# Transformer layer: gated linear and differential attention, routed experts, gated embedding

A Trainium2 kernel in Tile, and a series of changes to it. Each change is traced through the code, then its result is given.

The kernel streams weights through `wst` tiles, splits fp32 operands into high and low parts, and accumulates projections in the four `psa` banks while two lanes of generators (`back` and `side`) issue the attention work between units. Transposes, scores and other short-lived products use the four `psb` banks, which share the tag `pb`. The wrappers `V`, `A`, `E`, `Y` and `Q` keep the instructions of one engine in program order while `on` is true; waits between engines come from the reads and writes recorded for each tile. At the end, `down` and `scatter` finish the last experts while `gate` accumulates a projection into `pg`, using the parts that `turn` prepares. The closing loop over `pieces` applies the sigmoid, multiplies by `ple`, adds to `xh` and sums squares into `sso`; `scaled` and `finished` then normalise four blocks of 128 rows by 512 columns into `outs`.

## The inputs

The reference program's inputs, by name, type and shape:

~~~text
x: float32 [1, 256, 1024]
p: float32 [1, 1, 256, 256]
positions: int32 [1, 256]
attn_norm: float32 [1, 1024]
w_in: float32 [1, 1024, 5136]
w_a2: float32 [1, 16, 256]
b_a: float32 [1, 256]
gla_norm: float32 [1, 128]
lambda_q1: float32 [1, 64]
lambda_k1: float32 [1, 64]
lambda_q2: float32 [1, 64]
lambda_k2: float32 [1, 64]
diff_subln: float32 [1, 128]
w_branch_a: float32 [1, 512, 1024]
w_branch_b: float32 [1, 512, 1024]
w_out: float32 [1, 1024, 1024]
ffn_norm: float32 [1, 1024]
w_router_group: float32 [1, 1024, 4]
b_router_group: float32 [1, 4]
w_router_expert: float32 [1, 1024, 32]
b_router_expert: float32 [1, 32]
w_gate: float32 [1, 32, 1024, 256]
w_up: float32 [1, 32, 1024, 256]
w_down: float32 [1, 32, 256, 1024]
w_ple: float32 [1, 256, 1024]
ple_norm: float32 [1, 1024]
w_ple_gate: float32 [1, 1024, 1024]
final_norm: float32 [1024]
~~~

## The kernel

This version passes the check below. Parts that the changes do not touch are left out, as marked.

~~~python
from contextlib import ExitStack
import numpy as np
import concourse.bass as bass
import concourse.tile as tile
from concourse import mybir
from concourse.masks import make_identity
from concourse._compat import with_exitstack
F32 = mybir.dt.float32
F32R = mybir.dt.float32r
BF16 = mybir.dt.bfloat16
I32 = mybir.dt.int32
U32 = mybir.dt.uint32
AF = mybir.ActivationFunctionType
ALU = mybir.AluOpType
AX = mybir.AxisListType
PSUM = bass.MemoryType.PSUM
P = 128
T = 256
NT = T // P
D = 1024
KC = D // P
EPS = 1e-6
LAMBDA_INIT = 0.2
NEG = -3.0e38
NE = 32
CAP = 32
NQ = NE // 4
FE = 256
NSLOT = 22
NFREE = NSLOT - 11
EVERY = 3
LATE = 2
WARM = 4, 4, 2, 1, 2, 2, 2
LAG = 7
DUM1, DUM2, DUM3 = 2, 3, 0
C_GQK, C_GV, C_GR, C_AL = 0, 512, 1024, 1536
C_DQ, C_DK, C_DV, C_GA, C_GB = 1552, 2064, 2576, 3088, 4112
class Ordered:
    def __init__(self, tc, engine):
        self.tc, self.engine, self.on = tc, engine, True
    def __getattr__(self, name):
        def call(*args, **kwargs):
            ins = getattr(self.engine, name)(*args, **kwargs)
            return self.tc.keep_in_program_order(ins) if self.on else ins
        return call
# ... lines 46 to 52 left out
):
# ... lines 54 to 57 left out
    cst = ctx.enter_context(tc.tile_pool(name="cst", bufs=1))
    slots = ctx.enter_context(tc.tile_pool(name="slots", bufs=1))
    psa = ctx.enter_context(tc.tile_pool(name="psa", bufs=4, space=PSUM))
    psb = ctx.enter_context(tc.tile_pool(name="psb", bufs=4, space=PSUM))
    stage = ExitStack()
    wst = stage.enter_context(tc.tile_pool(name="wst", bufs=3))
    def slot(k, shape, dtype, name):
        return slots.tile([P] + shape, dtype, tag=f"S{k}", name=name)
    def acc_bank(name):
        return psa.tile([P, 512], F32, tag="pa", name=name)
    def bank(name):
        return psb.tile([P, 512], F32, tag="pb", name=name)
    V, A, E, Y, Q = (Ordered(tc, e) for e in (nc.vector, nc.scalar, nc.tensor, nc.sync, nc.gpsimd))
    def col(t, a):
        return a[:, t:t + 1]
    xh = cst.tile([P, NT, D], F32, name="xh")
# ... lines 74 to 88 left out
    wr = cst.tile([P, KC, 40], F32, name="wr")
    brt = cst.tile([P, 40], F32, name="brt")
    warm = cst.tile([P, 1], F32, name="warm")
# ... lines 92 to 97 left out
    ident = cst.tile([P, P], F32, name="ident")
    make_identity(nc, ident)
    halfpi = cst.tile([P, 1], F32, name="halfpi")
# ... lines 101 to 111 left out
    ind = cst.tile([P, 2], F32, name="ind")
# ... lines 113 to 118 left out
    cmask = cst.tile([P, P], F32, name="cmask")
    Q.memset(cmask, 0.0)
    Q.affine_select(cmask, cmask, pattern=[[-1, P]], compare_op=ALU.is_ge, fill=NEG, base=0, channel_multiplier=1)
    iota = cst.tile([P, NE], F32, name="iota")
    Q.iota(iota, pattern=[[1, NE]], base=0, channel_multiplier=0, allow_small_or_imprecise_dtypes=True)
    def rsqrt_steps(y, ss, scale):
        n = y.shape[-1]
        v = cst.tile([P, 8], F32, tag="rs_v", name="rs_v", bufs=2)[:, 0:n]
        a = cst.tile([P, 8], F32, tag="rs_a", name="rs_a", bufs=2)[:, 0:n]
# ... lines 128 to 140 left out
    def rsqrt(ss, n, scale, name):
        y = cst.tile([P, n], F32, tag=f"rs_{name}", name=f"{name}_y")
        for _ in rsqrt_steps(y, ss, scale):
            pass
        return y
# ... lines 146 to 154 left out
    def slot_of(i):
        return ring[i] if i < len(ring) else ring2[(i - len(ring)) % len(ring2)]
    halves = []
    def refill(n=1, whole=True):
        for _ in range(n):
            i = next(order, None)
# ... lines 161 to 180 left out
    def split(hi, lo, src, gain):
        if gain is None:
            return (A.activation(hi, src, AF.Copy),
                    V.tensor_tensor(lo, src, hi.bitcast(F32), ALU.subtract))
        return (A.activation(hi, src, AF.Copy, scale=gain),
                V.scalar_tensor_tensor(lo, src, gain, hi.bitcast(F32), ALU.mult, ALU.subtract))
    xT = [slot(i, [KC, T], F32R, f"xT{i}") for i in range(2)]
    sinT = cst.tile([P, NT, 8], F32, name="sinT")
    cosT = cst.tile([P, NT, 8], F32, name="cosT")
    def wait(n):
        for _ in range(n):
            yield 1
    def small_loads():
        yield from wait(6)
        for dst, src in ((wa2, w_a2), (babc, b_a.to_broadcast([P, 256])), (vecs[0:8, :], ffn_norm[0].rearrange("(k p) -> k p", p=P)), (vecs[8:9, :], gla_norm), (vecs[9:10, :], diff_subln),
                         *((lams[:, j, :], l.to_broadcast([P, 64])) for j, l in enumerate((lambda_q1, lambda_k1, lambda_q2, lambda_k2)))):
            yield 1
            Y.dma_start(dst, src)
    def rope_steps():
# ... lines 200 to 207 left out
        MAGIC = 12582912.0
# ... lines 209 to 226 left out
    def x_transposed():
        for q in range(2):
            for t in range(NT):
                xps[q, t] = bank(f"pxT{t}{q}")
                for j in range(4):
                    E.transpose(xps[q, t][:, j * P:(j + 1) * P], xh[:, t, (4 * q + j) * P:(4 * q + j + 1) * P], ident)
    def x_parts(k):
        q, j = k // 4, k % 4
        for t in range(NT):
            split(xT[0][:, k, t * P:(t + 1) * P], xT[1][:, k, t * P:(t + 1) * P], xps[q, t][:, j * P:(j + 1) * P], g_attn[:, k:k + 1])
    scr = cst.tile([P, P], BF16, name="scr")
    ssx = cst.tile([P, NT], F32, name="ssx")
    rstd = []
    ready = []
    def until(what):
        while what not in ready:
            yield 1
    def x_norm():
        yield from wait(4)
        for t in range(NT):
            yield 1
            A.activation(xsq, xh[:, t, :], AF.Square, accum_out=ssx[:, t:t + 1])
        rstd.append(cst.tile([P, NT], F32, name="rstd"))
        yield 1
        yield from rsqrt_steps(rstd[0], ssx, 1.0 / D)
        yield 1
        for t in range(NT):
            A.activation(gqk[t], gqk_acc[t], AF.Copy, scale=col(t, rstd[0]))
        ready.append("rstd")
    units, raws, parts, fill = [], {}, {}, list(range(NFREE))
    back, side = lanes = [[], []]
    def raw_load(i):
        if i < len(units) and i not in raws and i not in parts and i >= state["i"]:
            src, kc, n, name = units[i][0]
            raws[i] = wst.tile([P, kc, n], F32, tag="w_raw", name=f"{name}_r", bufs=4)
            Y.dma_start(raws[i], src.rearrange("(k p) n -> p k n", p=P))
    def part(i):
        if i < len(units) and i not in parts:
            src, kc, n, name = units[i][0]
            if i < KC:
                x_parts(i)
            parts[i] = [wst.tile([P, kc, n], F32R, tag=f"w_{c}", name=f"{name}_{c}") for c in "hl"]
            split(parts[i][0], parts[i][1], raws.pop(i), None)
    def step(n=1, lane=0):
        for _ in range(n):
            gens = lanes[lane]
            while gens:
                try:
                    waits[lane] = next(gens[0]) or 2
                    break
                except StopIteration:
                    gens.pop(0)
    def both(*gens):
        gens = list(gens)
        while gens:
            for g in list(gens):
                try:
                    next(g)
                except StopIteration:
                    gens.remove(g)
            yield 1
# ... lines 288 to 313 left out
    def mm3(acc, a, b, first, last):
        E.matmul(acc, a[0], b[0], start=first, stop=False)
        E.matmul(acc, a[1], b[0], start=False, stop=False)
        E.matmul(acc, a[0], b[1], start=False, stop=last)
    def stream(aT, nk, w, c0, name, done, mk=acc_bank):
        acc = []
        def emit(k):
            def f(ws):
                if k == 0:
                    acc.extend(mk(f"{name}_{t}") for t in range(NT))
                for t in range(NT):
                    mm3(acc[t], [a[:, k, t * P:(t + 1) * P] for a in aT], [w_[:, 0, :] for w_ in ws], k == 0, k == nk - 1)
            return f
        for k in range(nk):
            units.append(((w[k * P:(k + 1) * P, c0:c0 + 512], 1, 512, f"{name}_{k}"), emit(k),
                          (lambda: done(acc)) if k == nk - 1 else None))
    def proj(c0, dst, name, then=None):
        def done(acc):
            for t in range(NT):
                A.activation(dst[t], acc[t], AF.Copy, scale=col(t, rstd[0]))
            if then is not None:
                back.append(then())
        stream(xT, KC, w_in, c0, name, done)
    gq = slot(2, [4, 512], F32, "gq")
    gqk, gv = [gq[:, t, :] for t in range(NT)], [gq[:, 2 + t, :] for t in range(NT)]
    glc = slot(5, [2048], F32, "glc")
    xl = glc[:, 0:512].rearrange("p (t n) -> p t n", t=NT)
    la = glc[:, 512:1024].rearrange("p (t n) -> p t n", t=NT)
# ... lines 342 to 348 left out
    gains = cst.tile([P, 10], F32, name="gains")
    g_ffn, g_gla = gains[:, 0:8], gains[:, 8:9]
    g_diff = cst.tile([P, 1], F32, name="g_diff")
    nlam = cst.tile([P, 1], F32, name="nlam")
    def small_steps():
        pv = bank("pv2")
        E.transpose(pv[:, 0:10], vecs, ident[0:10, 0:10])
        V.tensor_copy(gains, pv[:, 0:10])
        V.tensor_scalar(g_diff, gains[:, 9:10], 1.0 - LAMBDA_INIT, None, ALU.mult)
        V.tensor_tensor(lams[:, 0::2, :], lams[:, 0::2, :], lams[:, 1::2, :], ALU.mult)
        V.tensor_reduce(lsum, lams[:, 0::2, :], AX.X, ALU.add)
        yield 1
        A.activation(lsum, lsum, AF.Exp)
        V.tensor_tensor(nlam, lsum[:, 1:2], lsum[:, 0:1], ALU.subtract)
        V.tensor_scalar(nlam, nlam, LAMBDA_INIT, None, ALU.subtract)
        yield 1
    back.append(both(rope_steps(), x_norm(), small_loads()))
    back.append(small_steps())
    pal = []
    def forget(k0):
        def f(ws):
            if k0 == 0:
                pal.append(acc_bank("pal"))
            for k in range(k0, k0 + 4):
                mm3(pal[0][:, 0:T], [w[:, k - k0, :] for w in ws], [a[:, k, :] for a in xT], k == 0, k == KC - 1)
            if k0:
                V.tensor_copy(alT, pal[0][0:16, 0:T])
        return f
    def log_gate():
        yield from until("rstd")
        for t in range(NT):
            pl = bank(f"pl{t}")
            E.matmul(pl[:, 0:256], alT[:, t * P:(t + 1) * P], wa2, start=True, stop=True)
            V.scalar_tensor_tensor(xl[:, t, :], pl[:, 0:256], col(t, rstd[0]), babc, ALU.mult, ALU.add)
        A.activation(la, xl, AF.Abs)
        A.activation(la, la, AF.Exp, scale=-1.0)
# ... lines 385 to 387 left out
        V.scalar_tensor_tensor(la, xl, 0.0, la, ALU.min, ALU.subtract)
        ready.append("la")
    for k0 in range(0, KC, 4):
        units.append(((w_in[k0 * P:(k0 + 4) * P, C_AL:C_AL + P], 4, P, f"w_al{k0}"), forget(k0),
                      (lambda: side.append(log_gate())) if k0 else None))
    gla = slot(3, [2048], F32, "gla")
    sts = gla[:, 0:1536].rearrange("p (i h j v) -> p i h j v", i=3, h=2, j=2)
    qd = gla[:, 1536:2048].rearrange("p (i n) -> p i n", i=2)
    glb = slot(4, [4, 4, P], F32, "glb")
    osl = slot(6, [4, 4, P], F32, "osl")
    oa, ob = [osl[:, t] for t in range(NT)], [osl[:, 2 + t] for t in range(NT)]
    decT = cst.tile([P, 2, 2 * NT], F32, name="decT")
    states = [None]
    Q.memset(gla[:, 0:1536], 0.0)
    Q.memset(glb[:, 0:2], 0.0)
    attT, qdT = [glb[:, t] for t in range(NT)], []
    ssa = cst.tile([P, NT, 4], F32, name="ssa")
    def gla_steps():
        yield from until("la")
        for t in range(NT):
            pb = bank(f"pb{t}")
            E.matmul(pb[:, 0:256], tri, la[:, t, :], start=True, stop=True)
            E.matmul(pb[:, 256:512], tru, la[:, t, :], start=True, stop=True)
            pd = bank(f"pd{t}")
            for hp in range(2):
                E.matmul(pd[:, 2 * hp:2 * hp + 2], la[:, t, hp * P:(hp + 1) * P], ind, start=True, stop=True)
            A.activation(decT[:, :, 2 * t:2 * t + 2], pd[:, 0:4].rearrange("p (h c) -> p h c", h=2), AF.Exp)
            A.activation(eb[:, 0, :], pb[:, 0:256], AF.Exp)
            A.activation(eb[:, 1, :], pb[:, 0:256], AF.Exp, scale=-1.0)
            A.activation(eb[:, 2, :], pb[:, 256:512], AF.Exp)
            V.scalar_tensor_tensor(qd[:, 0, :], gqk[t][:, 0:256], 0.125, eb[:, 0, :], ALU.mult, ALU.mult)
            V.tensor_tensor(qd[:, 1, :], gqk[t][:, 256:512], eb[:, 1, :], ALU.mult)
            Q.tensor_tensor(ke, gqk[t][:, 256:512], eb[:, 2, :], ALU.mult)
            yield
            pq = bank(f"pq{t}")
            for i in range(2):
                for hp in range(2):
                    E.transpose(pq[:, (2 * i + hp) * P:(2 * i + hp + 1) * P], qd[:, i, hp * P:(hp + 1) * P], ident)
            qkT = glb[:, 2 + t].rearrange("p (a b) c -> p a b c", a=2)
            V.tensor_copy(glb[:, 2 + t], pq.rearrange("p (a c) -> p a c", a=4))
            qdT.append(qkT)
            yield
            for j in range(2):
                pa = bank(f"pa{t}{j}")
                r = slice(64 * j, 64 * j + 64)
                for hp in range(2):
                    E.matmul(pa[:, hp * P:(hp + 1) * P], qkT[r, 1, hp, :], qkT[r, 0, hp, :], start=True, stop=True)
                V.copy_predicated(attT[t][:, j::2, :], gmask.bitcast(I32), pa[:, 0:256].rearrange("p (h c) -> p h c", h=2))
            yield 1
            for c in range(2 if t < NT - 1 else 1):
                rc = slice(64 * c, 64 * c + 64)
                pu = bank(f"pu{t}{c}")
                for h in range(4):
                    E.matmul(pu[64 * (h % 2):64 * (h % 2) + 64, (h // 2) * P:(h // 2 + 1) * P],
                                     ke[rc, h * 64:(h + 1) * 64], gv[t][rc, h * P:(h + 1) * P], start=True, stop=True)
                st = sts[:, 2 * t + c]
                for j in range(2):
                    r = slice(64 * j, 64 * j + 64)
                    for hp in range(2):
                        src = pu[r, hp * P:(hp + 1) * P]
                        if states[-1] is None:
                            V.tensor_copy(st[r, hp, j, :], src)
                        else:
                            V.scalar_tensor_tensor(st[r, hp, j, :], states[-1][r, hp, j, :],
                                                           decT[r, hp, 2 * t + c:2 * t + c + 1], src, ALU.mult, ALU.add)
                states.append(st)
            yield
        for t in range(NT):
            po = bank(f"po{t}")
            cs = [c for c in range(2) if states[2 * t + c] is not None]
            def intra(h, c=None):
                r = slice(0, P) if c is None else slice(64 * c, 64 * c + 64)
                E.matmul(po[r, h * P:(h + 1) * P], attT[t][:, h, r], gv[t][:, h * P:(h + 1) * P], start=h == 0,
                                 stop=h == 3 and c not in cs)
            for h in range(3):
                intra(h)
            for c in range(2):
                intra(3, c)
            for c in cs:
                for hp in range(2):
                    E.matmul(po[64 * c:64 * c + 64, hp * 256:(hp + 1) * 256], qdT[t][:, 0, hp, 64 * c:64 * c + 64],
                                     states[2 * t + c][:, hp].rearrange("p j v -> p (j v)"), start=False, stop=hp == 1)
            for h in range(4):
                A.activation(scr, po[:, h * P:(h + 1) * P], AF.Square, accum_out=ssa[:, t, h:h + 1])
            V.tensor_copy(oa[t].rearrange("p h v -> p (h v)"), po)
            yield 1
        fill.append(0)
    proj(C_GV, gv, "gv", gla_steps)
    dqk_s = slot(7, [NT, 2, 8, 64], F32, "dqk")
    dqk = [dqk_s[:, t] for t in range(NT)]
    dvs = slot(8, [4, 512], F32, "dvs")
    dv, sr = [dvs[:, t] for t in range(NT)], [dvs[:, 2 + t] for t in range(NT)]
    ssb = cst.tile([P, NT, 4], F32, name="ssb")
    def rotate():
        for t in range(NT):
            x1 = dqk[t].rearrange("p a h d -> p (a h) d")[:, :, 0:8]
            x2 = dqk[t].rearrange("p a h d -> p (a h) d")[:, :, 8:16]
            cb = cosT[:, t, :].unsqueeze(1).to_broadcast([P, 16, 8])
            sbc = sinT[:, t, :].unsqueeze(1).to_broadcast([P, 16, 8])
            rt = [rts[:, i] for i in range(4)]
            Q.tensor_tensor(rt[0], x1, cb, ALU.mult)
# ... lines 489 to 491 left out
            Q.tensor_tensor(x1, rt[0], rt[1], ALU.subtract)
            Q.tensor_tensor(x2, rt[2], rt[3], ALU.add)
        return diff_steps()
    def diff_steps():
        dTs = slot(3, [2, NT, 4, P], F32, "dTs")
        yield 1
        for t in range(NT):
            for i in range(2):
                pt = bank(f"pdT{t}{i}")
                for h in range(4):
                    E.transpose(pt[:, h * P:(h + 1) * P], dqk[t][:, i, 2 * h:2 * h + 2, :].rearrange("p c d -> p (c d)"), ident)
                V.tensor_copy(dTs[:, i, t], pt.rearrange("p (h t) -> p h t", h=4))
                yield 1
        sc0 = slot(5, [2048], F32, "sc0")
        sc1 = slot(4, [8, 256], F32, "sc1")
        ss, wTs = [sc0[:, 0:1024].rearrange("p (c k) -> p c k", c=8), sc1], [sc0[:, 1024:1536].rearrange("p (k h t) -> p k h t", k=1, h=4), dTs[:, 0]]
        mx = cst.tile([P, NT, 8], F32, name="mx")
        sm = cst.tile([P, NT, 8], F32, name="sm")
        def scores(t):
            nk, s = t + 1, ss[t]
            per = 512 // (nk * P)
            for g in range(8 // per):
                pp = bank(f"psc{t}{g}")
                for j in range(per):
                    hc = g * per + j
                    c, h = hc // 4, hc % 4
                    r = slice(64 * c, 64 * c + 64)
                    E.matmul(pp[:, j * nk * P:(j + 1) * nk * P], dTs[r, 0, t, h, :], dTs[r, 1, 0:nk, h, :], start=True, stop=True)
                pv3 = pp.rearrange("p (j k) -> p j k", j=per)
                sl = s[:, g * per:(g + 1) * per, :]
                if nk > 1:
                    A.activation(sl[:, :, 0:(nk - 1) * P], pv3[:, :, 0:(nk - 1) * P], AF.Copy)
                V.tensor_tensor(sl[:, :, (nk - 1) * P:], pv3[:, :, (nk - 1) * P:], cmask.unsqueeze(1).to_broadcast([P, per, P]), ALU.add)
                V.tensor_reduce(mx[:, t, g * per:(g + 1) * per], sl, AX.X, ALU.max)
                V.tensor_scalar(mx[:, t, g * per:(g + 1) * per], mx[:, t, g * per:(g + 1) * per], -0.125, None, ALU.mult)
                yield 1
        def exps(t):
            for hc in range(8):
                A.activation(ss[t][:, hc, :], ss[t][:, hc, :], AF.Exp, scale=0.125, bias=mx[:, t, hc:hc + 1], accum_out=sm[:, t, hc:hc + 1])
                if hc % 2:
                    yield 1
        def weights(t):
            s = ss[t]
            V.reciprocal(sm[:, t], sm[:, t])
            V.tensor_scalar(sm[:, t, 4:8], sm[:, t, 4:8], nlam, None, ALU.mult)
            for h in range(4):
                V.tensor_scalar(s[:, 4 + h, :], s[:, 4 + h, :], sm[:, t, 4 + h:5 + h], None, ALU.mult)
                V.scalar_tensor_tensor(s[:, h, :], s[:, h, :], sm[:, t, h:h + 1], s[:, 4 + h, :], ALU.mult, ALU.add)
                yield 1
        def outputs(t):
            nk, s, wT = t + 1, ss[t], wTs[t]
            for kt in range(nk):
                pt = bank(f"pwT{t}{kt}")
                for h in range(4):
# ... lines 546 to 550 left out
            for h in range(4):
                for kt in range(nk):
                    E.matmul(po[:, h * P:(h + 1) * P], wT[:, kt, h, :], dv[kt][:, h * P:(h + 1) * P],
                             start=kt == 0, stop=kt == nk - 1)
            V.tensor_copy(ob[t].rearrange("p h v -> p (h v)"), po)
            for h in range(4):
                A.activation(scr, po[:, h * P:(h + 1) * P], AF.Square, accum_out=ssb[:, t, h:h + 1])
                if h == 1:
                    yield 1
            fill.append(0)
            yield 1
        yield from scores(0)
        yield from both(exps(0), scores(1))
        yield from both(exps(1), weights(0))
        yield 1
        yield from outputs(0)
        yield from weights(1)
        yield 2
        yield from outputs(1)
    proj(C_DQ, [d[:, 0].rearrange("p h d -> p (h d)") for d in dqk], "dq")
    proj(C_DK, [d[:, 1].rearrange("p h d -> p (h d)") for d in dqk], "dk", rotate)
    proj(C_DV, dv, "dv")
    sg = [slot(9 + t, [2, D], F32, f"sg{t}") for t in range(NT)]
    def gate_r(acc):
        for t in range(NT):
            A.activation(sr[t], acc[t], AF.Copy, scale=col(t, rstd[0]))
        back.append(head_steps(1))
    def gate_ab(b, n):
        def done(acc):
            if b == n == 0:
                sgr.append(slot(7, [NT, 512], F32, "sgr"))
                A.activation(sgr[0], dvs[:, 2:4, :], AF.Sigmoid)
                side.append(head_steps(0))
            for t in range(NT):
                A.activation(sg[t][:, b, n * 512:(n + 1) * 512], acc[t], AF.Sigmoid, scale=col(t, rstd[0]))
        return done
    oTs, sgr = {}, []
    def head_steps(b):
        o, ss = ((oa, ssa), (ob, ssb))[b]
        r = cst.tile([P, 4 * NT], F32, name=f"ro{b}")
        yield from rsqrt_steps(r, ss.rearrange("p t h -> p (t h)"), 1.0 / P)
        for t in range(NT):
            (Q, V)[b].tensor_tensor(o[t], o[t], r[:, 4 * t:4 * t + 4].unsqueeze(2).to_broadcast([P, 4, P]), ALU.mult)
            if b == 0:
                Q.tensor_tensor(o[t], o[t], sr[t].rearrange("p (h v) -> p h v", h=4), ALU.mult)
                Q.tensor_tensor(o[t], o[t], sgr[0][:, t, :].rearrange("p (h v) -> p h v", h=4), ALU.mult)
            yield 1
        if b == 0:
            yield 5
        oT = slot((7, 4)[b], [2, 4, T], F32R, f"oT{b}")
        oTs[b] = oT
        for t in range(NT):
            pt = bank(f"poT{t}{b}")
            for h in range(4):
                E.transpose(pt[:, h * P:(h + 1) * P], o[t][:, h, :], ident)
            sl = [oT[:, i, :, t * P:(t + 1) * P] for i in range(2)]
            split(sl[0], sl[1], pt.rearrange("p (h t) -> p h t", h=4), (g_gla, g_diff)[b])
            yield 2 - b
    stream(xT, KC, w_in, C_GR, "gr", gate_r)
# ... lines 610 to 616 left out
    Y.dma_start(wr[:, :, 8:40], w_router_expert[0].rearrange("(k p) g -> p k g", p=P))
    Q.tensor_tensor(wr, wr, g_ffn.unsqueeze(2).to_broadcast([P, KC, 40]), ALU.mult)
    Y.dma_start(brt[:, 0:4], b_router_group.to_broadcast([P, 4]))
    Y.dma_start(brt[:, 8:40], b_router_expert.to_broadcast([P, NE]))
    run(len(units) - 4)
    for lane in (1, 0):
# ... lines 623 to 626 left out
    def branch(b, n):
        def done(acc):
            for t in range(NT):
                sl = sg[t][:, b, n * 512:(n + 1) * 512]
                V.tensor_tensor(sl, acc[t], sl, ALU.mult)
            if b == 1:
                back.append(merge_steps(n))
        return done
    def merge_steps(n):
        if n == 0:
            mT.extend(slot(i, [KC, T], F32R, f"mT{i}") for i in range(2))
        for t in range(NT):
            sl = sg[t][:, 0, n * 512:(n + 1) * 512]
            V.tensor_tensor(sl, sl, sg[t][:, 1, n * 512:(n + 1) * 512], ALU.add)
        yield 3
        for t in range(NT):
            pt = bank(f"pmT{t}{n}")
            for j in range(4):
                k = 4 * n + j
                E.transpose(pt[:, j * P:(j + 1) * P], sg[t][:, 0, k * P:(k + 1) * P], ident)
            sl = [mT[i][:, 4 * n:4 * n + 4, t * P:(t + 1) * P] for i in range(2)]
            split(sl[0], sl[1], pt.rearrange("p (k t) -> p k t", k=4), None)
            yield
        if n == 1:
# ... lines 651 to 655 left out
    def out_unit(k, n):
        def f(ws):
            if k == 0 and n == 0:
                accw.extend([acc_bank(f"wo{m}_{t}") for m in range(2)] for t in range(NT))
            if k == KC - 1 and n == 0:
                accw.append(ws)
                return
            ms = [(n, ws)] if k < KC - 1 else [(0, accw.pop()), (1, ws)]
            for t in range(NT):
                for m, w in ms:
                    mm3(accw[t][m], [a[:, k, t * P:(t + 1) * P] for a in mT], [w_[:, 0, :] for w_ in w], k == 0, k == KC - 1)
        return f
    for k in range(KC):
        for n in range(2):
            units.append(((w_out[k * P:(k + 1) * P, n * 512:(n + 1) * 512], 1, 512, f"wo{n}_{k}"), out_unit(k, n),
                          (lambda: fill.extend(range(2))) if (k, n) == (1, 1) else None))
    run(len(units))
    while back:
        step()
    ss2 = cst.tile([P, NT, 2], F32, name="ss2")
    ph1 = {}
    def h1_half(t, n):
        sl = xh[:, t, n * 512:(n + 1) * 512]
        V.tensor_tensor(sl, accw[t][n], sl, ALU.add)
        ph1[t, n] = bank(f"ph1T{t}{n}")
        for j in range(4):
            k = 4 * n + j
            E.transpose(ph1[t, n][:, j * P:(j + 1) * P], xh[:, t, k * P:(k + 1) * P], ident)
    def h1_square(t, n):
        A.activation(accw[t][n], xh[:, t, n * 512:(n + 1) * 512], AF.Square, scale=1.0 / 32, accum_out=ss2[:, t, n:n + 1])
# ... lines 686 to 694 left out
    wk = ctx.enter_context(tc.tile_pool(name="wk", bufs=1))
    scr = wk.tile([P, D], BF16, name="scr2")
    def xg_tile(name):
        return wk.tile([P, KC, P], F32, tag="xg", name=name)
    def ys_tile(name):
        return wk.tile([P, D], F32, tag="ys", name=name)
    onesb = wk.tile([P, P], BF16, name="onesb")
    Q.memset(onesb, 1.0)
    trib = wk.tile([P, P], BF16, name="trib")
    Q.affine_select(trib, onesb, pattern=[[1, P]], compare_op=ALU.is_ge, fill=0.0, base=0, channel_multiplier=-1)
    def transposed(dst, t, name):
        for q in range(2):
            pt = bank(f"{name}{t}{q}")
            for j in range(4):
                k = 4 * q + j
                E.transpose(pt[:, j * P:(j + 1) * P], xh[:, t, k * P:(k + 1) * P], ident)
            V.tensor_tensor(dst[:, 4 * q:4 * q + 4, :], pt.rearrange("p (k t) -> p k t", k=4),
                                    g_ffn[:, 4 * q:4 * q + 4].unsqueeze(2).to_broadcast([P, 4, P]), ALU.mult)
    lg = wk.tile([P, NT, 40], F32, name="lg")
    Mb = wk.tile([P, NT, NE], BF16, name="Mb")
    comb = wk.tile([P, NT, NE], F32, name="comb")
    rk = wk.tile([P, NT, NE], F32, name="rk")
    h1T = [xg_tile("h1T0"), ys_tile("h1T1").rearrange("p (k s) -> p k s", k=KC)]
    prs = [acc_bank(f"pr{t}") for t in range(NT)]
    rstd2 = wk.tile([P, NT], F32, name="rstd2")
    mhalf = wk.tile([P, 1], F32, name="mhalf")
    Q.memset(mhalf, -0.5)
    def inv_root(y, ms):
        V.scalar_tensor_tensor(y, ms[:, 0:1], EPS, ms[:, 1:2], ALU.add, ALU.add)
        Q.tensor_tensor(y, y, mhalf, ALU.pow)
# ... lines 725 to 734 left out
    def sm(shape, name, dt=F32):
        return wk.tile([P] + shape, dt, name=f"r_{name}")
# ... lines 737 to 741 left out
    def one_hot(q, t):
        if q not in dfs:
            dfs[q] = wk.tile([P, NT, 4, CAP], F32, tag="df", name=f"df{q}")
            pqs[q] = wk.tile([P, NT, 4 * CAP], F32, tag="pq", name=f"pq{q}")
        df = dfs[q][:, t]
        yield V.tensor_tensor(df, rk[:, t, 4 * q:4 * q + 4].unsqueeze(2).to_broadcast([P, 4, CAP]),
                              iota[:, 0:CAP].unsqueeze(1).to_broadcast([P, 4, CAP]), ALU.subtract)
        yield V.tensor_scalar(pqs[q][:, t, :], df.rearrange("p e s -> p (e s)"), 1.0, col(t, rstd2), ALU.is_equal, ALU.mult)
    def gather(q, t):
        if q not in pgs:
            pgs[q] = [bank(f"pxg{q}{kk}") for kk in range(2)]
        for kk in range(2):
            for j in range(4):
                k = 4 * kk + j
                E.matmul(pgs[q][kk][:, j * P:(j + 1) * P], xh[:, t, k * P:(k + 1) * P], pqs[q][:, t, :],
                         start=t == 0 and j == 0, stop=t == NT - 1 and j == 3)
                yield 1
# ... lines 759 to 781 left out
    def keep_warm(n):
        idle = bank("idle") if n else None
        for _ in range(n):
            E.matmul(idle[:, 0:P], ident, ident, start=True, stop=True)
# ... lines 786 to 806 left out
    def counts():
        pc = bank("pc")
        for t in range(NT):
            E.matmul(pc[:, 0:NE], onesb, Mb[:, t, :], start=t == 0, stop=t == NT - 1)
        cmax = wk.tile([P, 1], F32, name="cmax")
        over = wk.tile([P, 1], I32, name="over")
        V.tensor_reduce(cmax, pc[:, 0:NE], AX.X, ALU.max)
        V.tensor_scalar(over, cmax, CAP + 0.5, None, ALU.is_gt)
        return over
    def overflow():
        flag = nc.values_load(counts()[0:1, 0:1], min_val=0, max_val=1)
        with tc.If(flag > 0):
            cw = wk.tile([P, NT, NE], F32, name="ov_cw")
# ... lines 820 to 825 left out
            hT = wk.tile([P, 4, P], F32, tag="hT", name="ov_hT").rearrange("p (f t) s -> p f (t s)", f=2)
            hh = wk.tile([P, FE], F32, tag="hs", name="ov_h")
# ... lines 828 to 849 left out
    def ple_steps():
# ... lines 851 to 859 left out
        one = wk.tile([64, P], F32, name="one")
# ... lines 861 to 874 left out
        sse = wk.tile([P, NT, 2], F32, name="sse")
# ... lines 876 to 891 left out
    def experts_in(q):
        pw = wk.tile([P, NT, 4, CAP], F32, tag="pw", name=f"pw{q}")
# ... lines 894 to 922 left out
        hs = wk.tile([P, 256], F32, tag="hs", name=f"hs{q}")
# ... lines 924 to 951 left out
        else:
            hTs[q] = wk.tile([P, 4, P], F32, tag="hT", name=f"hT{q}")
            V.tensor_copy(hTs[q].rearrange("p a b -> p (a b)"), pt)
    for q in range(NQ - LATE):
# ... lines 956 to 966 left out
        ys = ys_tile(f"ys{q}")
        A.activation(ys[:, 0:512], py[0], AF.Copy)
        V.tensor_copy(ys[:, 512:1024], py[1])
        if q == 0:
            yp.extend([acc_bank(f"y{t}{n}") for n in range(2)] for t in range(NT))
        for t in range(NT):
            for n in range(2):
                E.matmul(yp[t][n], hT[:, 2 + t, :], ys[:, n * 512:(n + 1) * 512], start=q == 0, stop=q == NQ - LATE - 1)
        if q == 0:
            overflow()
        if q == 3:
            back.append(own)
        step(2)
    while back:
        step()
    rows, ple = kept
    one1 = wk.tile([P, 1], F32, name="one1")
    Q.memset(one1, 1.0)
    last_h, last_o = ys_tile("hT_last"), wk.tile([P, 4, P], F32R, tag="hT", name="oT_last")
    for c in range(LATE):
        q = NQ - LATE + c
        hTs[q] = last_h[:, c * 256:(c + 1) * 256].rearrange("p (a s) -> p a s", a=2)
        oTs_[q] = last_o[:, 2 * c:2 * c + 2, :]
        wsl[q] = wk.tile([P, 1], F32, name=f"wsl{q}")
    for q in range(NQ - LATE, NQ):
        experts_in(q)
    for t in range(NT):
        for n in range(2):
            sl = xh[:, t, n * 512:(n + 1) * 512]
            V.tensor_tensor(sl, yp[t][n], sl, ALU.add)
    V.on = A.on = E.on = Q.on = True
    h2T = [slot((ring[15], ring[17])[c], [KC, T], F32R, f"h2T{c}") for c in range(2)]
    first = tiles.index(("gu", NQ - 1, 6))
    ysb = wk.tile([P, 2, 2, 256], F32R, tag="xg", name="ys_last")
    pg, wgs = {}, {}
    def outs_of(c, i):
        return [ysb[:, (LATE * i + c) % 2, j, :] for j in range(2)]
    def down(c, i):
        q = NQ - LATE + c
        wt, py = wtiles.pop(("dq", q, i)), bank(f"pyq{c}{i}")
        for f in range(2):
            for e in range(4):
                E.matmul(py[32 * e:32 * e + 32, 0:256], hTs[q][:, f, 32 * e:32 * e + 32], wt[:, 2 * e + f, :],
                         start=f == 0, stop=f == 1)
        split(*outs_of(c, i), py[:, 0:256], None)
    def scatter(c, i):
        if c == 0:
            pzs[i] = bank(f"pz{i}")
        for t in range(NT):
            for j, y in enumerate(outs_of(c, i)):
                E.matmul(pzs[i][:, t * 256:(t + 1) * 256], oTs_[NQ - LATE + c][:, t, :], y,
                         start=c == t == j == 0, stop=c == LATE - 1 and t == j == 1)
        if c == LATE - 1:
            sl = xh[:, :, i * 256:(i + 1) * 256]
            V.tensor_tensor(sl, pzs[i].rearrange("p (t n) -> p t n", t=NT), sl, ALU.add)
    def wg_parts(i):
        raw = wtiles.pop(("wg", 0, i))
        wgs[i] = [slot(slot_of(first + 2 * i + c), [2, D], F32R, f"wg{i}{c}") for c in range(2)]
        for k in range(2):
            A.activation(wgs[i][0][:, k, :], raw[:, k, :], AF.Copy)
        return [lambda k=k: V.tensor_tensor(wgs[i][1][:, k, :], raw[:, k, :], wgs[i][0][:, k, :].bitcast(F32), ALU.subtract)
                for k in range(2)]
    def turn(i):
        pt = bank(f"ph2T{i}")
        for j in range(2):
            for t in range(NT):
                E.transpose(pt[:, j * T + t * P:j * T + (t + 1) * P], xh[:, t, (2 * i + j) * P:(2 * i + j + 1) * P], ident)
        los = wg_parts(i)
        los[0]()
        split(*[h[:, 2 * i:2 * i + 2, :].rearrange("p k t -> p (k t)") for h in h2T], pt, None)
        los[1]()
    def gate(i, k, c, t, n):
        if (t, n) not in pg:
            pg[t, n] = acc_bank(f"pg{t}{n}")
        E.matmul(pg[t, n], h2T[c == 1][:, 2 * i + k, t * P:(t + 1) * P], wgs[i][c == 2][:, k, n * 512:(n + 1) * 512],
                 start=i == k == c == 0, stop=i == 3 and k == 1 and c == 2)
    pzs = {}
    for c in range(LATE):
        down(c, 0)
        keep_warm(WARM[4 + c])
        scatter(c, 0)
    turn(0)
    for i in range(3):
        g = [(i, k, c, t, n) for c in range(3) for k in range(2) for t in range(NT) for n in range(2)]
        order = ((3, lambda: down(0, i + 1)), (5, lambda: scatter(0, i + 1)), (2, lambda: down(1, i + 1)),
                 (5, lambda: scatter(1, i + 1)), (5, lambda: turn(i + 1)), (4, None))
        for count, then in order:
            for _ in range(count):
                gate(*g.pop(0))
            if then:
                then()
    sgs = slot(slot_of(first + 9), [NT, D], F32, "sgs")
    sso = wk.tile([P, NT, 3], F32, name="sso")
    ro = [wk.tile([P, 1], F32, name=f"ro_{t}") for t in range(NT)]
    pieces = [(0, 0, 512, 0), (0, 512, 1024, 1), (1, 0, 512, 0), (1, 512, 768, 1), (1, 768, 1024, 2)]
    def sig(t, a, b, j):
        A.activation(sgs[:, t, a:b], pg[t, a // 512][:, a % 512:a % 512 + b - a], AF.Sigmoid)
    def mul(t, a, b, j):
        V.tensor_tensor(sgs[:, t, a:b], sgs[:, t, a:b], ple[:, t, a:b], ALU.mult)
    def add(t, a, b, j):
        V.tensor_tensor(xh[:, t, a:b], xh[:, t, a:b], sgs[:, t, a:b], ALU.add)
    def square(t, a, b, j):
        A.activation(scr[:, 0:b - a], xh[:, t, a:b], AF.Square, scale=1.0 / 32, accum_out=sso[:, t, j:j + 1])
    def square_v(t, a, b, j):
        V.scalar_tensor_tensor(scr[:, 512:512 + b - a], xh[:, t, a:b], 1.0 / D, xh[:, t, a:b], ALU.mult, ALU.mult,
                               accum_out=sso[:, t, j:j + 1])
    def normed(t, n):
        cs = slice(n * 512, (n + 1) * 512)
        Q.tensor_tensor(sgs[:, t, cs], xh[:, t, cs], rows[:, 1, cs], ALU.mult)
    def scaled(t, n):
        sl = sgs[:, t, n * 512:(n + 1) * 512]
        A.activation(sl, sl, AF.Copy, scale=ro[t])
        A.dma_start(outs[t * P:(t + 1) * P, n * 512:(n + 1) * 512], sl)
    def finished(t, n):
        sl = xh[:, t, n * 512:(n + 1) * 512]
        V.scalar_tensor_tensor(sl, sl, ro[t], rows[:, 1, n * 512:(n + 1) * 512], ALU.mult, ALU.mult)
        Y.dma_start(outs[t * P:(t + 1) * P, n * 512:(n + 1) * 512], sl)
    for banks in (((0, 0), (0, 1)), ((1, 0),), ((1, 1),)):
        for c in range(3):
            for t, n in banks:
                for k in range(2):
                    gate(3, k, c, t, n)
    b00, b01, b10, h0, h1 = pieces
    for f, p_ in ((sig, b00), (mul, b00), (add, b00), (sig, b01), (mul, b01), (add, b01), (square, b00), (sig, b10), (mul, b10),
                  (square, b01), (sig, h0), (sig, h1), (add, b10), (mul, h0), (square, b10), (mul, h1), (add, h0), (square, h0),
                  (add, h1), (square_v, h1)):
        f(*p_)
        if f is add and p_ in (b01, b10):
            normed(p_[0], p_[1] // 512)
        if (f, p_) == (sig, h0):
            inv_root(ro[0], sso[:, 0, 0:2])
    V.tensor_tensor(sso[:, 1, 0:1], sso[:, 1, 0:1], sso[:, 1, 1:2], ALU.add)
    inv_root(ro[1], sso[:, 1, 0:3:2])
    scaled(0, 1)
    finished(0, 0)
    scaled(1, 0)
    finished(1, 1)
_INS = ['x', 'p', 'positions', 'attn_norm', 'w_in', 'w_a2', 'b_a', 'gla_norm', 'lambda_q1', 'lambda_k1',
        'lambda_q2', 'lambda_k2', 'diff_subln', 'w_branch_a', 'w_branch_b', 'w_out', 'ffn_norm',
        'w_router_group', 'b_router_group', 'w_router_expert', 'b_router_expert', 'w_gate', 'w_up', 'w_down',
        'w_ple', 'ple_norm', 'w_ple_gate', 'final_norm']
_OUTS = [((1, 256, 1024), 'float32')]
def kernel(**inputs):
    import numpy as _np
    import concourse.bacc as _bacc
    import concourse.tile as _tile
    from concourse import mybir as _mybir
    from concourse.bass_utils import run_bass_kernel_spmd as _run
    nc = _bacc.Bacc("TRN2", target_bir_lowering=False, num_devices=1)
    arrays, args = {}, []
    for name in _INS:
        a = _np.ascontiguousarray(inputs[name])
        arrays[f"in_{name}_dram"] = a
        args.append(nc.dram_tensor(f"in_{name}_dram", a.shape, _mybir.dt.from_np(a.dtype), kind="ExternalInput").ap())
    for i, (shape, dtype) in enumerate(_OUTS):
        dt = _mybir.dt.from_np(_np.dtype(dtype))
        args.append(nc.dram_tensor(f"out_{i}_dram", shape, dt, kind="ExternalOutput").ap())
# ... lines 1124 to 1129 left out
~~~

## The check

Each version is built for the chip and then run in the instruction-level simulator with its race detector on. The run must end, and the outputs must be finite and agree with the reference within bounds. A version can fail by a data race (a PSUM bank conflict among them), a semaphore race, a deadlock, NaN or inf, wrong values, a read of memory that it has not written, or a refusal by the build. The simulator fills memory that was never written with NaN and refuses most reads of bytes that still belong to an earlier tile. Tile gives a tile its slot at its first write; tiles of one tag take their slots in the order in which the code first writes them, while other ready work may be reordered; a deadlock over slots is found when the kernel is built.

## Change 1, to the kernel above

~~~diff
--- before.py
+++ after.py
@@ -1076,7 +1076,7 @@
     def scaled(t, n):
         sl = sgs[:, t, n * 512:(n + 1) * 512]
         A.activation(sl, sl, AF.Copy, scale=ro[t])
-        A.dma_start(outs[t * P:(t + 1) * P, n * 512:(n + 1) * 512], sl)
+        Y.dma_start(outs[t * P:(t + 1) * P, n * 512:(n + 1) * 512], sl)
     def finished(t, n):
         sl = xh[:, t, n * 512:(n + 1) * 512]
         V.scalar_tensor_tensor(sl, sl, ro[t], rows[:, 1, n * 512:(n + 1) * 512], ALU.mult, ALU.mult)
@@ -1091,14 +1091,14 @@
                   (square, b01), (sig, h0), (sig, h1), (add, b10), (mul, h0), (square, b10), (mul, h1), (add, h0), (square, h0),
                   (add, h1), (square_v, h1)):
         f(*p_)
-        if f is add and p_ in (b01, b10):
+        if f is add and p_ in (b00, b01, b10):
             normed(p_[0], p_[1] // 512)
         if (f, p_) == (sig, h0):
             inv_root(ro[0], sso[:, 0, 0:2])
+        if (f, p_) in ((square, b10), (square, h0)):
+            scaled(0, int(p_ is h0))
     V.tensor_tensor(sso[:, 1, 0:1], sso[:, 1, 0:1], sso[:, 1, 1:2], ALU.add)
     inv_root(ro[1], sso[:, 1, 0:3:2])
-    scaled(0, 1)
-    finished(0, 0)
     scaled(1, 0)
     finished(1, 1)
 _INS = ['x', 'p', 'positions', 'attn_norm', 'w_in', 'w_a2', 'b_a', 'gla_norm', 'lambda_q1', 'lambda_k1',
~~~

The change applies `normed` to `b00` too, replaces `finished(0, 0)` with `scaled(0, 0)`, issues both row-0 `scaled` calls inside the piece loop, and moves `scaled`'s stores to `Y`. Two things are to be checked: whether `normed(0, 0)` overwrites `sgs[:, 0, 0:512]` only after `add` has read it, and whether `ro[0]` and the matching `normed` result are written before each `scaled(0, n)`.

`add` on `b00` is the third step: `V` reads `sgs[:, 0, 0:512]` and writes the sum into `xh[:, 0, 0:512]`. `normed(0, 0)` is issued directly after it on `Q`, reads that `xh` half and overwrites the same `sgs` half, so both the read and the new sum order it behind `add`. Later, `square` on `b00` reads only `xh`, and no other step touches this half of `sgs` before `scaled(0, 0)`. The overwrite loses nothing.

`square` on `b00` and `b01`, steps 7 and 10, write `sso[:, 0, 0:2]`; `inv_root(ro[0], ...)` follows step 11, `(sig, h0)`. `scaled(0, 0)` follows step 15, since `int(p_ is h0)` is 0 for `b10`, and `scaled(0, 1)` follows step 18 with value 1. `normed(0, 1)` stands after step 6. `A` waits for `Q`'s `pow`, which waits for `V`, which waits for squares already ahead on `A`, so no circle forms. Each `Y` store in `scaled` reads the `sl` that its activation writes. The blocks (0, 0), (0, 1), (1, 0) and (1, 1) are each stored once.

Verdict: it passes the check.

Result: the version passed the check.

## Change 2, on top of change 1

~~~diff
--- before.py
+++ after.py
@@ -427,12 +427,13 @@
             V.tensor_copy(glb[:, 2 + t], pq.rearrange("p (a c) -> p a c", a=4))
             qdT.append(qkT)
             yield
+            pas = [bank(f"pa{t}{j}") for j in range(2)]
+            for hp in range(2):
+                for j in range(2):
+                    r = slice(64 * j, 64 * j + 64)
+                    E.matmul(pas[j][:, hp * P:(hp + 1) * P], qkT[r, 1, hp, :], qkT[r, 0, hp, :], start=True, stop=True)
             for j in range(2):
-                pa = bank(f"pa{t}{j}")
-                r = slice(64 * j, 64 * j + 64)
-                for hp in range(2):
-                    E.matmul(pa[:, hp * P:(hp + 1) * P], qkT[r, 1, hp, :], qkT[r, 0, hp, :], start=True, stop=True)
-                V.copy_predicated(attT[t][:, j::2, :], gmask.bitcast(I32), pa[:, 0:256].rearrange("p (h c) -> p h c", h=2))
+                V.copy_predicated(attT[t][:, j::2, :], gmask.bitcast(I32), pas[j][:, 0:256].rearrange("p (h c) -> p h c", h=2))
             yield 1
             for c in range(2 if t < NT - 1 else 1):
                 rc = slice(64 * c, 64 * c + 64)
@@ -510,21 +511,24 @@
         def scores(t):
             nk, s = t + 1, ss[t]
             per = 512 // (nk * P)
-            for g in range(8 // per):
-                pp = bank(f"psc{t}{g}")
+            ng = 8 // per
+            for g in range(ng // 2):
+                pps = [bank(f"psc{t}{g}{c}") for c in range(2)]
                 for j in range(per):
-                    hc = g * per + j
-                    c, h = hc // 4, hc % 4
-                    r = slice(64 * c, 64 * c + 64)
-                    E.matmul(pp[:, j * nk * P:(j + 1) * nk * P], dTs[r, 0, t, h, :], dTs[r, 1, 0:nk, h, :], start=True, stop=True)
-                pv3 = pp.rearrange("p (j k) -> p j k", j=per)
-                sl = s[:, g * per:(g + 1) * per, :]
-                if nk > 1:
-                    A.activation(sl[:, :, 0:(nk - 1) * P], pv3[:, :, 0:(nk - 1) * P], AF.Copy)
-                V.tensor_tensor(sl[:, :, (nk - 1) * P:], pv3[:, :, (nk - 1) * P:], cmask.unsqueeze(1).to_broadcast([P, per, P]), ALU.add)
-                V.tensor_reduce(mx[:, t, g * per:(g + 1) * per], sl, AX.X, ALU.max)
-                V.tensor_scalar(mx[:, t, g * per:(g + 1) * per], mx[:, t, g * per:(g + 1) * per], -0.125, None, ALU.mult)
-                yield 1
+                    h = g * per + j
+                    for c in range(2):
+                        r = slice(64 * c, 64 * c + 64)
+                        E.matmul(pps[c][:, j * nk * P:(j + 1) * nk * P], dTs[r, 0, t, h, :], dTs[r, 1, 0:nk, h, :], start=True, stop=True)
+                for c in range(2):
+                    pv3 = pps[c].rearrange("p (j k) -> p j k", j=per)
+                    hs = slice(4 * c + g * per, 4 * c + (g + 1) * per)
+                    sl = s[:, hs, :]
+                    if nk > 1:
+                        A.activation(sl[:, :, 0:(nk - 1) * P], pv3[:, :, 0:(nk - 1) * P], AF.Copy)
+                    V.tensor_tensor(sl[:, :, (nk - 1) * P:], pv3[:, :, (nk - 1) * P:], cmask.unsqueeze(1).to_broadcast([P, per, P]), ALU.add)
+                    V.tensor_reduce(mx[:, t, hs], sl, AX.X, ALU.max)
+                    V.tensor_scalar(mx[:, t, hs], mx[:, t, hs], -0.125, None, ALU.mult)
+                    yield 1
         def exps(t):
             for hc in range(8):
                 A.activation(ss[t][:, hc, :], ss[t][:, hc, :], AF.Exp, scale=0.125, bias=mx[:, t, hc:hc + 1], accum_out=sm[:, t, hc:hc + 1])
@@ -575,6 +579,11 @@
         for t in range(NT):
             A.activation(sr[t], acc[t], AF.Copy, scale=col(t, rstd[0]))
         back.append(head_steps(1))
+    def gate_r_steps():
+        sgr.append(slot(7, [NT, 512], F32, "sgr"))
+        for t in range(NT):
+            yield 1
+            A.activation(sgr[0][:, t, :], sr[t], AF.Sigmoid)
     def gate_ab(b, n):
         def done(acc):
             if b == n == 0:
~~~

The change alternates the partition halves of the `pa` and `psc` matmuls over pairs of banks, regroups `scores` by `c`, and defines `gate_r_steps`. Two things are to be checked: whether `h` and `hs` put every head's scores and `mx` where `exps` and `weights` read them, and whether the four `pb` buffers can serve paired banks, one still unread across a `yield`, without a slot deadlock.

For `t` = 0, `per` is 4 and `ng // 2` is 1, so `h` runs 0 to 3 and `hs` is 0:4, then 4:8. For `t` = 1, `per` is 2 and `g` runs 0 to 1: `h` is `2 * g + j` and `hs` starts at `4 * c + 2 * g`. Column group `j` of `pps[c]` therefore lands at index `4 * c + h`, which is the `hc` of `exps` and the `h`, `4 + h` pair of `weights`. Rows 0-63 and 64-127 write different banks, as "PSUM — Partial Sum Buffer" in the Trainium skill requires of different row tiles that run at the same time, and every matmul is a complete group on its own columns.

Both `pas` banks are filled and read with no `yield` between. In `scores`, `pps[1]` stays unread across one `yield`, and both banks are read before the next pair is claimed. `diff_steps` follows `gla_steps` in `back`, `exps` claims no bank, and on `side` `head_steps(0)` fills and splits one `poT` bank per resume. Two score banks plus one make three of four, so a free slot remains. `gate_r_steps` is only defined.

Verdict: it passes the check.

Result: the version passed the check.

## Change 3, to the kernel above

~~~diff
--- before.py
+++ after.py
@@ -1076,7 +1076,7 @@
     def scaled(t, n):
         sl = sgs[:, t, n * 512:(n + 1) * 512]
         A.activation(sl, sl, AF.Copy, scale=ro[t])
-        A.dma_start(outs[t * P:(t + 1) * P, n * 512:(n + 1) * 512], sl)
+        Y.dma_start(outs[t * P:(t + 1) * P, n * 512:(n + 1) * 512], sl)
     def finished(t, n):
         sl = xh[:, t, n * 512:(n + 1) * 512]
         V.scalar_tensor_tensor(sl, sl, ro[t], rows[:, 1, n * 512:(n + 1) * 512], ALU.mult, ALU.mult)
@@ -1093,7 +1093,7 @@
         f(*p_)
         if f is add and p_ in (b01, b10):
             normed(p_[0], p_[1] // 512)
-        if (f, p_) == (sig, h0):
+        if (f, p_) == (mul, b10):
             inv_root(ro[0], sso[:, 0, 0:2])
     V.tensor_tensor(sso[:, 1, 0:1], sso[:, 1, 0:1], sso[:, 1, 1:2], ALU.add)
     inv_root(ro[1], sso[:, 1, 0:3:2])
~~~

The change moves `scaled`'s stores from the `A` queue to `Y` and issues `inv_root(ro[0], sso[:, 0, 0:2])` after `(mul, b10)` instead of after `(sig, h0)`. Two things are to be checked: whether both columns of `sso[:, 0, 0:2]` are written before `inv_root` reads them, and whether each store on `Y` waits for the activation that scales its part of `sgs`.

`square` on `b00` is the 7th step and writes `sso[:, 0, 0:1]`; `mul` on `b10` is the 9th, and `square` on `b01`, the only writer of `sso[:, 0, 1:2]`, is the 10th. `inv_root` is now issued between the 9th and the 10th. Its first instruction on `V` adds `ms[:, 0:1]`, `EPS` and `ms[:, 1:2]`, where `ms` is `sso[:, 0, 0:2]`. For column 0 there is an earlier write to wait for. For column 1 there is none; the recorded order is the reverse, and `A`'s later `square` on `b01` must wait until `V` has read. `sso` got its slot at the 7th step, yet the bytes of column 1 still hold what an earlier tile left there. The read of `sso` on `V` takes those bytes.

`scaled`'s store on `Y` reads the `sl` that `A.activation` writes, so the dependency across queues holds it back, and this place is in order.

On a chip, too, the leftover value would enter `ro[0]`, which `scaled(0, 1)` and `finished(0, 0)` apply to all of rows 0-127.

Verdict: it reads memory that it has not written, or goes out of bounds.

Result: the version read memory that it had not written, or went out of bounds.

~~~text
RuntimeError: Attempt to read data for sbuf tensor sso_3731 (id: 610) accessed memory that's potentially conflicting with
  - wo0_7_l_2111 (line 268, id: 414)
~~~
